# A change to a kernel

A Trainium2 kernel in Tile for eight cores. Each change is traced through the code before it is run; then its result is given, and at the end why.

## The inputs

From the reference program:

~~~python
D_MODEL = 1024
BATCH = 1
SEQ = 512
DEPTH = 1
DEC_BATCH = 1
DEC_SEQ = 512
PAST_LEN = 128
N_HEADS = 8
N_KV_HEADS = 2
Q_GROUP = N_HEADS // N_KV_HEADS
HEAD_DIM = 64
WINDOW = 128
ATTN_BLOCK = 128
ATTN_WIDTH = N_HEADS * HEAD_DIM
KV_WIDTH = N_KV_HEADS * HEAD_DIM
N_FOURIER_GROUPS = 8
FOURIER_GROUP_DIM = 64
FOURIER_WIDTH = N_FOURIER_GROUPS * FOURIER_GROUP_DIM
N_BRANCHES = 2
IN_WIDTH = FOURIER_WIDTH + ATTN_WIDTH + 2 * KV_WIDTH + N_BRANCHES * D_MODEL
PEER_HEADS = 8
PEER_NKEYS = 128
PEER_N_EXPERTS = PEER_NKEYS * PEER_NKEYS
PEER_TOPK = 16
PEER_KEY_DIM = 128
PEER_CHUNK = 128
PLE_DIM = 256
DEEPNORM_ALPHA = (2 * DEPTH) ** 0.25
DEEPNORM_BETA = (8 * DEPTH) ** -0.25
LN_EPS = 1e-5
NEG_INF = -1e30
kernel_name = 'hybrid_fnet_swa_peer_encoder'
_drawn_inputs = setup_float32
def setup_float32(seed: int = 0) -> dict:
    key = jax.random.key(0)
    ks = jax.random.split(key, 24)
    f32 = jnp.float32
    def nrm(k, shape, scale):
        return jax.random.normal(k, shape, f32) * scale
    return {
        'x_prompt': nrm(ks[0], (BATCH, SEQ, D_MODEL), 1.0),
        'x_sample': nrm(ks[1], (DEC_BATCH, DEC_SEQ, D_MODEL), 1.0),
        'p_prompt': nrm(ks[2], (DEPTH, BATCH, SEQ, PLE_DIM), 1.0),
        'p_sample': nrm(ks[3], (DEPTH, DEC_BATCH, DEC_SEQ, PLE_DIM), 1.0),
        'emb_ln_g': 1.0 + nrm(ks[4], (D_MODEL,), 0.02),
        'emb_ln_b': nrm(ks[5], (D_MODEL,), 0.02),
        'w_in': nrm(ks[6], (DEPTH, D_MODEL, IN_WIDTH), D_MODEL ** -0.5),
        'attn_sink': nrm(ks[7], (DEPTH, N_HEADS), 1.0),
        'w_fourier_out': nrm(ks[8], (DEPTH, FOURIER_WIDTH, D_MODEL), FOURIER_WIDTH ** -0.5),
        'w_attn_out': nrm(ks[9], (DEPTH, ATTN_WIDTH, D_MODEL), ATTN_WIDTH ** -0.5),
        'w_out': nrm(ks[10], (DEPTH, D_MODEL, D_MODEL), DEEPNORM_BETA * D_MODEL ** -0.5),
        'ln1_g': 1.0 + nrm(ks[11], (DEPTH, D_MODEL), 0.02),
        'ln1_b': nrm(ks[12], (DEPTH, D_MODEL), 0.02),
        'peer_w_q': nrm(ks[13], (DEPTH, D_MODEL, PEER_HEADS * 2 * PEER_KEY_DIM), D_MODEL ** -0.5),
        'peer_keys': nrm(ks[14], (DEPTH, PEER_HEADS, 2, PEER_NKEYS, PEER_KEY_DIM), PEER_KEY_DIM ** -0.5),
        'peer_u': nrm(ks[15], (DEPTH, PEER_N_EXPERTS, D_MODEL), D_MODEL ** -0.5),
        'peer_v': nrm(ks[16], (DEPTH, PEER_N_EXPERTS, D_MODEL), DEEPNORM_BETA),
        'ple_w_gate': nrm(ks[17], (DEPTH, D_MODEL, D_MODEL), D_MODEL ** -0.5),
        'ple_w_proj': nrm(ks[18], (DEPTH, PLE_DIM, D_MODEL), DEEPNORM_BETA * PLE_DIM ** -0.5),
        'ln2_g': 1.0 + nrm(ks[19], (DEPTH, D_MODEL), 0.02),
        'ln2_b': nrm(ks[20], (DEPTH, D_MODEL), 0.02),
    }
def setup_float32(seed=0):
    import zlib
    import numpy as np
    out = dict(_drawn_inputs(seed))
    spreads = {}
    factors = {'attn_sink': 6.114, 'ln2_g': 2.835, 'ln2_b': 2.949}
    for name, (base, spread) in spreads.items():
        noise = np.random.default_rng([zlib.crc32(name.encode()), seed]).standard_normal(out[name].shape)
        drawn = base * np.exp(spread * noise) if base else spread * noise
        out[name] = __import__('jax').numpy.asarray(drawn.astype(out[name].dtype))
    for name, factor in factors.items():
        out[name] = (out[name] * factor).astype(out[name].dtype)
    return out
def setup_inputs():
    return {k: jnp.asarray(v).astype(jnp.bfloat16) for k, v in setup_float32(0).items()}
~~~

## The kernel

This version passes the check below. Lines that stand in the diff are not repeated here, as marked.

~~~python
import numpy as np
import ml_dtypes
from concourse import mybir, bass
from concourse.kernels.custom_comms import mesh
BF = mybir.dt.bfloat16
F32 = mybir.dt.float32
I32 = mybir.dt.int32
AF = mybir.ActivationFunctionType
ALU = mybir.AluOpType
AX = mybir.AxisListType
RG = [list(range(8))]
ALPHA = 2 ** 0.25
# ... lines 13 to 18 stand in the diff
def _consts():
    bf = ml_dtypes.bfloat16
    S = 512
    n = np.arange(S)
    dft = np.zeros((4, 128, 4, 256), np.float64)
    csum = np.zeros((4, 128, 1), np.float32)
    dist = np.zeros((4, 128, 384), np.float64)
    for b in range(4):
        t = 128 * b + np.arange(128)
        for j in range(4):
            s = ((b + j) % 4) * 128 + np.arange(128)
            ang = 2 * np.pi * ((s[:, None] * t[None, :]) % S) / S
            dft[b, :, j, :128] = np.cos(ang) / np.sqrt(S)
            dft[b, :, j, 128:] = np.sin(ang) / np.sqrt(S)
        if b == 0:
            csum[b] = np.sqrt(S)
        rel = np.arange(128)[:, None] + 128 - np.arange(384)[None, :]
        kpos = (b - 1) * 128 + np.arange(384)[None, :]
        ok = (np.abs(rel) <= 128) & (kpos >= 0) & (kpos < S)
        dist[b] = np.where(ok, -np.abs(rel), -1e30)
    m = np.arange(64)
    ang = 2 * np.pi * np.outer(m, m) / 64
    cd = np.zeros((128, 128))
    sd = np.zeros((128, 128))
    for g in range(2):
        cd[g * 64:(g + 1) * 64, g * 64:(g + 1) * 64] = np.cos(ang) / 8
        sd[g * 64:(g + 1) * 64, g * 64:(g + 1) * 64] = -np.sin(ang) / 8
    eye = np.eye(128)
    slope = np.concatenate([eye * 2.0 ** -(h + 1) for h in range(NH)], axis=1)
# ... lines 48 to 63 stand in the diff
    with ExitStack() as st:
        pp = st.enter_context(tc.sbuf_pool(name="pp", bufs=1))
        psm = st.enter_context(tc.psum_pool(name="psm", bufs=6))
        pst = st.enter_context(tc.psum_pool(name="pst", bufs=2))
        def mm():
            return psm.tile([128, 512], F32, name="mm", tag="mm")
        def tr():
            return pst.tile([128, 1024], BF, name="tr", tag="tr")
        pack = pp.tile([128, 1536], BF, name="pack")
        ident = pack[:, 0:128]
        cdm = pack[:, 128:256]
# ... lines 75 to 81 stand in the diff
        g2 = pp.tile([128, 2, 1024], BF, name="g2")
        lnT = pp.tile([128, 32], F32, name="lnT")
        es = ExitStack()
        pa = es.enter_context(tc.sbuf_pool(name="pa", bufs=1))
        xs = [pa.tile([128, 1024], BF, name=f"xs{j}") for j in range(4)]
# ... lines 87 to 102 stand in the diff
            SC.dma_start(out=lnrow[8 * i:8 * i + 8, :], in_=ins[nme].rearrange("(k p) -> k p", p=128))
        for i, nme in enumerate(("ln1_g", "ln1_b")):
            SC.dma_start(out=lnrow[16 + 8 * i:24 + 8 * i, :], in_=ins[nme][0].rearrange("(k p) -> k p", p=128))
        w_in = ins["w_in"][0].rearrange("(k p) c -> p k c", p=128)
        slot1 = lambda nm: pp.tile([128, 16384], BF, name=nm, tag="slot1")
        slot2 = lambda nm: pp.tile([128, 10240], BF, name=nm, tag="slot2")
        slot3 = lambda nm: pp.tile([128, 16384], BF, name=nm, tag="slot3")
# ... lines 110 to 157 stand in the diff
        gT, bT, g1T, b1T = lnT[:, 0:8], lnT[:, 8:16], lnT[:, 16:24], lnT[:, 24:32]
        xT = {}
        for j in (0, 1, 3):
            pt = tr()
            for k in range(8):
                PE.transpose(pt[:, k * 128:(k + 1) * 128], xn[j][:, k * 128:(k + 1) * 128], ident)
            t = pa.tile([128, 8, 128], BF, name=f"xT{j}")
            for k in range(8):
                if k % 2:
                    V.tensor_scalar(out=t[:, k, :], in0=pt[:, k * 128:(k + 1) * 128], scalar1=gT[:, k:k + 1], scalar2=bT[:, k:k + 1], op0=ALU.mult, op1=ALU.add)
# ... lines 168 to 195 stand in the diff
            for k in range(8):
                PE.matmul(ps[:, c * 128:(c + 1) * 128], lhsT=wqkv[:, k, c * 128:(c + 1) * 128], rhs=xT[0][:, k, :], start=(k == 0), stop=(k == 7))
        SC.activation(out=qT[:].rearrange("p a b -> p (a b)"), in_=ps[:], func=AF.Copy, scale=0.125)
        kT = pa.tile([128, 2, 384], BF, name="kT")
        ps = mm()
        for s, j in enumerate((3, 0, 1)):
            for k in range(8):
                PE.matmul(ps[:, s * 128:(s + 1) * 128], lhsT=wqkv[:, k, 512:640], rhs=xT[j][:, k, :], start=(k == 0), stop=(k == 7))
        for kv in range(2):
            for hf in range(2):
                (V.tensor_copy if hf else SC.copy)(out=kT[hf * 64:hf * 64 + 64, kv, :], in_=ps[kv * 64:kv * 64 + 64, 0:384])
        vt = pa.tile([128, 3, 128], BF, name="vt")
        ps = mm()
        for s, j in enumerate((3, 0, 1)):
            for k in range(8):
                PE.matmul(ps[:, s * 128:(s + 1) * 128], lhsT=xT[j][:, k, :], rhs=wqkv[:, k, 640:768], start=(k == 0), stop=(k == 7))
        V.tensor_copy(vt[:].rearrange("p a b -> p (a b)"), ps[:, 0:384])
        psO = mm()
        rsum = pa.tile([128, 8], F32, name="rsum")
        negm = pa.tile([128, 8], F32, name="negm")
        mx = pa.tile([128, 8], F32, name="mx")
        for h in range(NH):
            c, half, kv = h // 2, h % 2, h // 4
            pr = slice(half * 64, half * 64 + 64)
            ps = mm()
            PE.matmul(ps[:, 0:384], lhsT=qT[pr, c, :], rhs=kT[pr, kv, :], start=True, stop=False)
            PE.matmul(ps[:, 0:384], lhsT=pack[:, 512 + h * 128:512 + (h + 1) * 128], rhs=dist[:], start=False, stop=True)
            V.tensor_reduce(out=mx[:, h:h + 1], in_=ps[:, 0:384], axis=AX.X, op=ALU.max)
            V.tensor_scalar(out=negm[:, h:h + 1], in0=mx[:, h:h + 1], scalar1=sink[:, h:h + 1], scalar2=-1.0, op0=ALU.max, op1=ALU.mult)
            pe_ = pa.tile([128, 384], BF, name=f"pexp{h % 2}")
            SC.activation(out=pe_[:], in_=ps[:, 0:384], func=AF.Exp, bias=negm[:, h:h + 1], accum_out=rsum[:, h:h + 1])
            pt = tr()
            for s in range(3):
                PE.transpose(pt[:, s * 128:(s + 1) * 128], pe_[:, s * 128:(s + 1) * 128], ident)
            pTt = pa.tile([128, 384], BF, name=f"pTt{h % 2}")
            nc.any.tensor_copy(pTt[:], pt[:, 0:384])
            for s in range(3):
                PE.matmul(psO[:, h * 64:(h + 1) * 64], lhsT=pTt[:, s * 128:(s + 1) * 128], rhs=vt[:, s, kv * 64:kv * 64 + 64], start=(s == 0), stop=(s == 2))
        es_ = pa.tile([128, 8], F32, name="es_")
        V.tensor_tensor(out=es_[:], in0=sink[:], in1=negm[:], op=ALU.add)
        SC.activation(out=es_[:], in_=es_[:], func=AF.Exp)
        V.tensor_tensor(out=es_[:], in0=es_[:], in1=rsum[:], op=ALU.add)
        V.reciprocal(es_[:], es_[:])
        ob = pa.tile([128, 8, 64], BF, name="ob")
        V.tensor_tensor(out=ob[:], in0=psO[:].rearrange("p (h d) -> p h d", h=8), in1=es_[:].unsqueeze(2).to_broadcast([128, 8, 64]), op=ALU.mult)
        pt = tr()
# ... lines 242 to 254 stand in the diff
            cs = slice(c * 512, (c + 1) * 512)
# ... lines 256 to 266 stand in the diff
        for k in range(8):
# ... lines 268 to 275 stand in the diff
            ps = mm()
            for k in range(8):
                PE.matmul(ps[:], lhsT=mgT[:, k, :], rhs=wout[:, k, cs], start=(k == 0), stop=(k == 7))
            V.scalar_tensor_tensor(out=y1[:, cs], in0=xr[:, cs], scalar=ALPHA, in1=ps[:], op0=ALU.mult, op1=ALU.add)
        rs1 = layer_stats(y1, "y1")
        xn1 = pa.tile([128, 1024], BF, name="xn1", tag="mg")
        V.tensor_scalar(out=xn1[:], in0=y1[:], scalar1=rs1[:, 0:1], scalar2=rs1[:, 1:2], op0=ALU.mult, op1=ALU.add)
        pt = tr()
        for k in range(8):
            PE.transpose(pt[:, k * 128:(k + 1) * 128], xn1[:, k * 128:(k + 1) * 128], ident)
        for k in range(8):
            if k % 2:
                V.tensor_scalar(out=x1T[:, k, :], in0=pt[:, k * 128:(k + 1) * 128], scalar1=g1T[:, k:k + 1], scalar2=b1T[:, k:k + 1], op0=ALU.mult, op1=ALU.add)
            else:
                SC.activation(out=x1T[:, k, :], in_=pt[:, k * 128:(k + 1) * 128], func=AF.Identity, scale=g1T[:, k:k + 1], bias=b1T[:, k:k + 1])
        mesh.tile_mesh_allgather_device(tc, xall[:], x1T[:], "R p k t -> S p R k t", replica_groups=RG)
        GP.tensor_tensor(out=base[:], in0=xn1[:], in1=gb[:, 2, :], op=ALU.mult)
        GP.tensor_tensor(out=base[:], in0=base[:], in1=gb[:, 3, :], op=ALU.add)
# ... lines 294 to 310 stand in the diff
            kt = pb.tile([128, 1024], BF, name="kt", tag="unat", bufs=3)
            SY.dma_start(out=kt[:].rearrange("p (l d) -> p l d", l=8), in_=kd[:, c * 8:(c + 1) * 8, :])
# ... lines 313 to 331 stand in the diff
        qh = tk[:, 8192:10240].rearrange("p (a b) -> p a b", a=16)
        ql = tk[:, 10240:12288].rearrange("p (a b) -> p a b", a=16)
        msk = pb.tile([128, 2], I32, name="msk")
        V.memset(msk[:, 0:1], -128)
        V.memset(msk[:, 1:2], -16384)
        for c4 in range(4):
            ps = mm()
            for c in range(4):
                for k in range(8):
                    PE.matmul(ps[:, c * 128:(c + 1) * 128], lhsT=wq[:, k, (c4 * 4 + c) * 128:(c4 * 4 + c + 1) * 128], rhs=x1T[:, k, :], start=(k == 0), stop=(k == 7))
            SC.copy(out=qh[:, c4 * 4:(c4 + 1) * 4, :].rearrange("p a b -> p (a b)"), in_=ps[:])
            V.tensor_tensor(out=ql[:, c4 * 4:(c4 + 1) * 4, :].rearrange("p a b -> p (a b)"), in0=ps[:], in1=qh[:, c4 * 4:(c4 + 1) * 4, :].rearrange("p a b -> p (a b)"), op=ALU.subtract)
            ps2 = mm()
            for c in range(4):
                PE.matmul(ps2[:, c * 128:(c + 1) * 128], lhsT=qh[:, c4 * 4 + c, :], rhs=keysT[:, c4 * 4 + c, :], start=True, stop=False)
                PE.matmul(ps2[:, c * 128:(c + 1) * 128], lhsT=ql[:, c4 * 4 + c, :], rhs=keysT[:, c4 * 4 + c, :], start=False, stop=True)
            V.scalar_tensor_tensor(out=pk[:, c4 * 4:(c4 + 1) * 4, :].bitcast(I32), in0=ps2[:].rearrange("p (a b) -> p a b", a=4).bitcast(I32), scalar=msk[:, 0:1],
                                   in1=iotai[:].unsqueeze(1).to_broadcast([128, 4, 128]), op0=ALU.bitwise_and, op1=ALU.bitwise_or)
        tkv = lambda off, n, a: tk[:, off:off + 2 * n].bitcast(F32).rearrange("p (a b) -> p a b", a=a)
        t16 = pb.tile([128, 8, 2, 16], F32, name="t16")
        for l in range(16):
            h, p_ = l // 2, l % 2
            V.max(out=t16[:, h, p_, 0:8], in_=pk[:, l, :])
            V.match_replace(out=pk2[:, l, :], in_to_replace=t16[:, h, p_, 0:8], in_values=pk[:, l, :], imm_value=-3.0e38)
            V.max(out=t16[:, h, p_, 8:16], in_=pk2[:, l, :])
        i1s = pb.tile([128, 8, 16], I32, name="i1s")
        i2s = pb.tile([128, 8, 16], I32, name="i2s")
        V.tensor_scalar(out=i1s[:], in0=t16[:, :, 0, :].bitcast(I32), scalar1=127, scalar2=7, op0=ALU.bitwise_and, op1=ALU.logical_shift_left)
        V.tensor_scalar(out=i2s[:], in0=t16[:, :, 1, :].bitcast(I32), scalar1=127, scalar2=None, op0=ALU.bitwise_and)
        td = tkv(15488, 256, 16)
        tf = t16[:].rearrange("p h q k -> p (h q) k")
        V.tensor_tensor(out=td, in0=tf, in1=tf[:, :, 0:1].to_broadcast([128, 16, 16]), op=ALU.subtract)
        tdv = td.rearrange("p (h q) k -> p h q k", q=2)
        V.tensor_scalar(out=tdv[:, :, 1, :], in0=tdv[:, :, 1, :], scalar1=-SHIFT, scalar2=None, op0=ALU.add)
        cand = tkv(12288, 400, 8)
        cidx = tkv(13088, 400, 8).bitcast(I32)
        groups = []
        off = 0
        for a, nb in ((0, 16), (1, 8), (2, 5), (3, 4), (4, 3)):
            groups.append((off, slice(a, a + 1), slice(0, nb), nb))
            off += nb
        groups.append((off, slice(5, 16), slice(0, 1), 11))
        off += 11
        groups.append((off, slice(5, 8), slice(1, 2), 3))
        for off, sa, sb, n in groups:
            os_ = slice(off, off + n)
            V.tensor_tensor(out=cand[:, :, os_], in0=tdv[:, :, 0, sa].to_broadcast([128, 8, n]), in1=tdv[:, :, 1, sb].to_broadcast([128, 8, n]), op=ALU.add)
            V.tensor_tensor(out=cidx[:, :, os_], in0=i1s[:, :, sa].to_broadcast([128, 8, n]), in1=i2s[:, :, sb].to_broadcast([128, 8, n]), op=ALU.bitwise_or)
        fs = pb.tile([128, 8, 16], F32, name="fs")
        cand2 = tkv(13888, 400, 8)
        def top16(src):
            for h in range(8):
                V.max(out=fs[:, h, 0:8], in_=src[:, h, :])
                V.match_replace(out=cand2[:, h, :], in_to_replace=fs[:, h, 0:8], in_values=src[:, h, :], imm_value=-3.0e38)
                V.max(out=fs[:, h, 8:16], in_=cand2[:, h, :])
        top16(cand)
        drop = tkv(14688, 400, 8)
        V.tensor_tensor(out=drop, in0=cand, in1=fs[:, :, 15:16].to_broadcast([128, 8, 50]), op=ALU.is_lt)
        V.scalar_tensor_tensor(out=cand.bitcast(I32), in0=cand.bitcast(I32), scalar=msk[:, 1:2], in1=cidx, op0=ALU.bitwise_and, op1=ALU.bitwise_or)
        V.scalar_tensor_tensor(out=cand, in0=drop, scalar=-1.0e30, in1=cand, op0=ALU.mult, op1=ALU.add)
        top16(cand)
        ge = pb.tile([128, 8, 16], F32, name="ge")
        SC.activation(out=ge[:], in_=fs[:], func=AF.Exp, bias=SHIFT)
        gs_ = pb.tile([128, 8], F32, name="gs_")
        V.tensor_reduce(out=gs_[:], in_=ge[:], axis=AX.X, op=ALU.add)
        V.reciprocal(gs_[:], gs_[:])
        rt = pb.tile([128, 3, 128], BF, name="rt")
        V.tensor_tensor(out=rt[:, 0, :].rearrange("p (h k) -> p h k", h=8), in0=ge[:], in1=gs_[:].unsqueeze(2).to_broadcast([128, 8, 16]), op=ALU.mult)
        ei = pb.tile([128, 2, 128], I32, name="ei")
        fsi = fs[:].rearrange("p h k -> p (h k)").bitcast(I32)
        V.tensor_scalar(out=ei[:, 0, :], in0=fsi, scalar1=16383, scalar2=7, op0=ALU.bitwise_and, op1=ALU.logical_shift_right)
        V.tensor_scalar(out=ei[:, 1, :], in0=fsi, scalar1=127, scalar2=None, op0=ALU.bitwise_and)
        V.tensor_copy(rt[:, 1:3, :], ei[:])
# ... lines 405 to 473 stand in the diff
~~~

## The check

Each version is built for the chip and then run in the instruction-level simulator with its race detector on. The run must end, and the outputs must be finite and agree with the reference within bounds. A version can fail by a data race, a semaphore race, a deadlock, NaN or inf, wrong values, a read of memory that it has not written, or a refusal by the build. The simulator fills memory that was never written with NaN and refuses most reads of bytes that still belong to an earlier tile. Tile gives a tile its slot at its first write; tiles of one tag take their slots in the order in which the code first writes them, while other ready work may be reordered; a deadlock over slots is found when the kernel is built.

## Change 1, to the kernel above

~~~diff
--- before.py
+++ after.py
@@ -13,6 +13,7 @@
 EPS = 1e-5
 NH = 8
 SHIFT = 2.0 ** -6
+TB = 16
 def input_shard_spec():
     ax = ("core_a", "core_b", "hbm")
     return {"peer_u": (None, ax, None), "peer_v": (None, ax, None)}
@@ -48,16 +49,20 @@
     iota = np.broadcast_to(np.arange(128)[None, :], (128, 128))
     pack = np.concatenate([eye, cd, sd, iota, slope], axis=1)
     return (dft.reshape(4, 128, 1024).astype(bf), csum, dist.astype(bf), pack.astype(bf),
-            np.ascontiguousarray(iota).astype(np.int32))
+            np.ascontiguousarray(iota).astype(np.int32),
+            np.broadcast_to(np.eye(8)[:, None, :], (8, 128, 8)).astype(np.float32).copy(),
+            np.broadcast_to(np.arange(128)[None, :, None], (128, 128, TB)).reshape(128, 128 * TB).astype(bf))
 def kernel(tc, ins, outs):
     nc = tc.nc
     V, SC, PE, GP, SY = nc.vector, nc.scalar, nc.tensor, nc.gpsimd, nc.sync
-    dft_np, csum_np, dist_np, pack_np, iota_np = _consts()
+    dft_np, csum_np, dist_np, pack_np, iota_np, sel_np, iotax_np = _consts()
     dft_d = nc.inline_tensor(dft_np, name="dft_c")
     csum_d = nc.inline_tensor(csum_np, name="csum_c")
     dist_d = nc.inline_tensor(dist_np, name="dist_c")
     pack_d = nc.inline_tensor(pack_np, name="pack_c")
     iota_d = nc.inline_tensor(iota_np, name="iota_c")
+    sel_d = nc.inline_tensor(sel_np, name="sel_c")
+    iotax_d = nc.inline_tensor(iotax_np, name="iotax_c")
     pid = nc.sync.partition_id()
     blk = nc.sync.snap(pid % 4)
     from contextlib import ExitStack
@@ -75,7 +80,6 @@
         sdm = pack[:, 256:384]
         iotab = pack[:, 384:512]
         iotai = pp.tile([128, 128], I32, name="iotai")
-        uT = pp.tile([128, 16, 8, 128], BF, name="uT")
         xall = pp.tile([128, 8, 8, 128], BF, name="xall")
         base = pp.tile([128, 1024], F32, name="base")
         x1T = pp.tile([128, 8, 128], BF, name="x1T")
@@ -87,16 +91,14 @@
         pT = pp.tile([128, 2, 128], BF, name="pT")
         pin = pa.tile([128, 256], BF, name="pin")
         with tc.If(pid < 4) as cmp:
-            for j in range(4):
+            for j in (0, 1, 3, 2):
                 SY.dma_start(out=xs[j][:], in_=ins["x_prompt"][0, bass.ds(((blk + j) % 4) * 128, 128), :])
             SY.dma_start(out=pin[:], in_=ins["p_prompt"][0, 0, bass.ds(blk * 128, 128), :])
         with cmp.Else():
-            for j in range(4):
+            for j in (0, 1, 3, 2):
                 SY.dma_start(out=xs[j][:], in_=ins["x_sample"][0, bass.ds(((blk + j) % 4) * 128, 128), :])
             SY.dma_start(out=pin[:], in_=ins["p_sample"][0, 0, bass.ds(blk * 128, 128), :])
         SC.dma_start(out=pack[:], in_=pack_d[:, :])
-        dft = pa.tile([128, 4, 256], BF, name="dft")
-        SY.dma_start(out=dft[:].rearrange("p a b -> p (a b)"), in_=dft_d[bass.ds(blk, 1), :, :].rearrange("o p c -> p (o c)"))
         gb = pa.tile([128, 4, 1024], BF, name="gb")
         lnrow = pa.tile([32, 128], BF, name="lnrow")
         for i, nme in enumerate(("emb_ln_g", "emb_ln_b")):
@@ -110,48 +112,53 @@
         w2 = slot2("w2")
         wf = w2[:, 0:4096].rearrange("p (k c) -> p k c", k=8)
         wqkv = w2[:, 4096:10240].rearrange("p (k c) -> p k c", k=8)
-        SY.dma_start(out=wf, in_=w_in[:, :, 0:512])
         SY.dma_start(out=wqkv, in_=w_in[:, :, 512:1280])
         dist = pa.tile([128, 384], BF, name="dist")
         SY.dma_start(out=dist[:], in_=dist_d[bass.ds(blk, 1), :, :].rearrange("o p c -> p (o c)"))
         csum = pa.tile([128, 1], F32, name="csum")
         SY.dma_start(out=csum[:], in_=csum_d[bass.ds(blk, 1), :, :].rearrange("o p c -> p (o c)"))
+        dft = pa.tile([128, 4, 256], BF, name="dft")
+        SY.dma_start(out=dft[:].rearrange("p a b -> p (a b)"), in_=dft_d[bass.ds(blk, 1), :, :].rearrange("o p c -> p (o c)"))
+        SY.dma_start(out=wf, in_=w_in[:, :, 0:512])
         w1 = slot1("wg")
         wg = w1[:].rearrange("p (k c) -> p k c", k=8)
-        SY.dma_start(out=wg, in_=w_in[:, :, 1280:3328])
+        for c in range(4):
+            SY.dma_start(out=wg[:, :, c * 512:(c + 1) * 512], in_=w_in[:, :, 1280 + c * 512:1792 + c * 512])
         w3 = slot3("w3")
         wfo = w3[:, 0:4096].rearrange("p (k c) -> p k c", k=4)
         wao = w3[:, 4096:8192].rearrange("p (k c) -> p k c", k=4)
         wout = w3[:, 8192:16384].rearrange("p (k c) -> p k c", k=8)
         sink = pa.tile([128, 8], BF, name="sink")
         SC.dma_start(out=sink[:], in_=ins["attn_sink"][0:1, :].to_broadcast([128, 8]))
-        for i, nme in enumerate(("emb_ln_g", "emb_ln_b")):
-            SC.dma_start(out=gb[:, i, :], in_=ins[nme][:].unsqueeze(0).to_broadcast([128, 1024]))
         SY.dma_start(out=wfo, in_=ins["w_fourier_out"][0].rearrange("(k p) c -> p k c", p=128))
         SY.dma_start(out=wao, in_=ins["w_attn_out"][0].rearrange("(k p) c -> p k c", p=128))
         SY.dma_start(out=wout, in_=ins["w_out"][0].rearrange("(k p) c -> p k c", p=128))
+        for i, nme in enumerate(("emb_ln_g", "emb_ln_b")):
+            SY.dma_start(out=gb[:, i, :], in_=ins[nme][:].unsqueeze(0).to_broadcast([128, 1024]))
+        sel = pp.tile([128, 8], F32, name="sel")
+        SY.dma_start(out=sel[:], in_=sel_d[bass.ds(pid, 1), :, :].rearrange("o p c -> p (o c)"))
         for i, nme in enumerate(("ln1_g", "ln1_b", "ln2_g", "ln2_b")):
             SY.dma_start(out=(gb[:, 2 + i, :] if i < 2 else g2[:, i - 2, :]), in_=ins[nme][0:1, :].to_broadcast([128, 1024]))
         SC.dma_start(out=iotai[:], in_=iota_d[:, :])
         mhalf = pp.tile([128, 1], F32, name="mhalf")
         V.memset(mhalf[:], -0.5)
-        def layer_stats(x, tagp):
-            s6 = pp.tile([128, 2, 6], F32, name="s6" + tagp)
+        def layer_stats(x, tagp, m=128):
+            s6 = pp.tile([m, 2, 6], F32, name="s6" + tagp)
             for h in range(2):
                 V.bn_stats(out=s6[:, h, :], in_=x[:, h * 512:(h + 1) * 512])
-            mv = pp.tile([128, 2], F32, name="mv" + tagp)
+            mv = pp.tile([m, 2], F32, name="mv" + tagp)
             V.bn_aggr(out=mv[:], in_=s6[:].rearrange("p a b -> p (a b)"))
-            rs = pp.tile([128, 2], F32, name="rs" + tagp)
+            rs = pp.tile([m, 2], F32, name="rs" + tagp)
             V.tensor_scalar(out=mv[:, 1:2], in0=mv[:, 1:2], scalar1=EPS, scalar2=None, op0=ALU.add)
-            GP.tensor_tensor(out=rs[:, 0:1], in0=mv[:, 1:2], in1=mhalf[:], op=ALU.pow)
+            GP.tensor_tensor(out=rs[:, 0:1], in0=mv[:, 1:2], in1=mhalf[0:m, :], op=ALU.pow)
             V.scalar_tensor_tensor(out=rs[:, 1:2], in0=mv[:, 0:1], scalar=-1.0, in1=rs[:, 0:1], op0=ALU.mult, op1=ALU.mult)
             return rs
-        xn = []
-        for j in range(4):
+        xn = {}
+        for j in (0, 1, 3, 2):
             rs = layer_stats(xs[j], f"x{j}")
             t = pa.tile([128, 1024], BF, name=f"xn{j}")
             V.tensor_scalar(out=t[:], in0=xs[j][:], scalar1=rs[:, 0:1], scalar2=rs[:, 1:2], op0=ALU.mult, op1=ALU.add)
-            xn.append(t)
+            xn[j] = t
         pt = tr()
         PE.transpose(pt[:, 0:32], lnrow[:], ident[0:32, 0:32])
         V.tensor_copy(lnT[:], pt[:, 0:32])
@@ -168,28 +175,6 @@
                 else:
                     SC.activation(out=t[:, k, :], in_=pt[:, k * 128:(k + 1) * 128], func=AF.Identity, scale=gT[:, k:k + 1], bias=bT[:, k:k + 1])
             xT[j] = t
-        yT = pa.tile([128, 8, 256], BF, name="yT")
-        for k in range(8):
-            ps = mm()
-            for j in range(4):
-                PE.matmul(ps[:, 0:256], lhsT=xn[j][:, k * 128:(k + 1) * 128], rhs=dft[:, j, :], start=(j == 0), stop=(j == 3))
-            if k % 2:
-                V.tensor_scalar(out=yT[:, k, :], in0=ps[:, 0:256], scalar1=gT[:, k:k + 1], scalar2=None, op0=ALU.mult)
-            else:
-                SC.activation(out=yT[:, k, :], in_=ps[:, 0:256], func=AF.Copy, scale=gT[:, k:k + 1])
-        V.scalar_tensor_tensor(out=yT[:, :, 0], in0=bT, scalar=csum[:, 0:1], in1=yT[:, :, 0], op0=ALU.mult, op1=ALU.add)
-        zT = pa.tile([128, 4, 256], BF, name="zT")
-        for c in range(4):
-            ps = mm()
-            for k in range(8):
-                PE.matmul(ps[:, 0:256], lhsT=wf[:, k, c * 128:(c + 1) * 128], rhs=yT[:, k, :], start=(k == 0), stop=(k == 7))
-            V.tensor_copy(zT[:, c, :], ps[:, 0:256])
-        fT = pa.tile([128, 4, 128], BF, name="fT")
-        ps = mm()
-        for c in range(4):
-            PE.matmul(ps[:, c * 128:(c + 1) * 128], lhsT=cdm, rhs=zT[:, c, 0:128], start=True, stop=False)
-            PE.matmul(ps[:, c * 128:(c + 1) * 128], lhsT=sdm, rhs=zT[:, c, 128:256], start=False, stop=True)
-        V.tensor_copy(fT[:].rearrange("p a b -> p (a b)"), ps[:])
         qT = pa.tile([128, 4, 128], BF, name="qT")
         ps = mm()
         for c in range(4):
@@ -242,13 +227,35 @@
         oT = pa.tile([128, 4, 128], BF, name="oT")
         for c in range(4):
             PE.transpose(pt[:, c * 128:(c + 1) * 128], ob[:].rearrange("p h d -> p (h d)")[:, c * 128:(c + 1) * 128], ident)
-        V.tensor_copy(oT[:].rearrange("p a b -> p (a b)"), pt[:, 0:512])
-        sg = pa.tile([128, 2048], BF, name="sg")
-        for c in range(4):
+        V.tensor_scalar(out=oT[:].rearrange("p a b -> p (a b)"), in0=pt[:, 0:512], scalar1=0.5, scalar2=None, op0=ALU.mult)
+        yT = pa.tile([128, 8, 256], BF, name="yT")
+        for k in range(8):
             ps = mm()
+            for j in range(4):
+                PE.matmul(ps[:, 0:256], lhsT=xn[j][:, k * 128:(k + 1) * 128], rhs=dft[:, j, :], start=(j == 0), stop=(j == 3))
+            if k % 2:
+                V.tensor_scalar(out=yT[:, k, :], in0=ps[:, 0:256], scalar1=gT[:, k:k + 1], scalar2=None, op0=ALU.mult)
+            else:
+                SC.activation(out=yT[:, k, :], in_=ps[:, 0:256], func=AF.Copy, scale=gT[:, k:k + 1])
+        V.scalar_tensor_tensor(out=yT[:, :, 0], in0=bT, scalar=csum[:, 0:1], in1=yT[:, :, 0], op0=ALU.mult, op1=ALU.add)
+        zT = pa.tile([128, 4, 256], BF, name="zT")
+        for c in range(4):
+            ps = mm()
+            for k in range(8):
+                PE.matmul(ps[:, 0:256], lhsT=wf[:, k, c * 128:(c + 1) * 128], rhs=yT[:, k, :], start=(k == 0), stop=(k == 7))
+            V.tensor_copy(zT[:, c, :], ps[:, 0:256])
+        fT = pa.tile([128, 4, 128], BF, name="fT")
+        ps = mm()
+        for c in range(4):
+            PE.matmul(ps[:, c * 128:(c + 1) * 128], lhsT=cdm, rhs=zT[:, c, 0:128], start=True, stop=False)
+            PE.matmul(ps[:, c * 128:(c + 1) * 128], lhsT=sdm, rhs=zT[:, c, 128:256], start=False, stop=True)
+        V.tensor_scalar(out=fT[:].rearrange("p a b -> p (a b)"), in0=ps[:], scalar1=0.5, scalar2=None, op0=ALU.mult)
+        sg = pa.tile([128, 2048], F32, name="sg")
+        for c in range(4):
+            ps = mm()
             for k in range(8):
                 PE.matmul(ps[:], lhsT=xT[0][:, k, :], rhs=wg[:, k, c * 512:(c + 1) * 512], start=(k == 0), stop=(k == 7))
-            SC.activation(out=sg[:, c * 512:(c + 1) * 512], in_=ps[:], func=AF.Sigmoid)
+            SC.activation(out=sg[:, c * 512:(c + 1) * 512], in_=ps[:], func=AF.Tanh, scale=0.5)
         mg = pa.tile([128, 1024], BF, name="mg")
         mt = pa.tile([128, 2, 512], BF, name="mt")
         for c in range(2):
@@ -256,11 +263,11 @@
             psf = mm()
             for k in range(4):
                 PE.matmul(psf[:], lhsT=fT[:, k, :], rhs=wfo[:, k, cs], start=(k == 0), stop=(k == 3))
-            V.tensor_tensor(out=mt[:, c, :], in0=psf[:], in1=sg[:, cs], op=ALU.mult)
+            V.scalar_tensor_tensor(out=mt[:, c, :], in0=sg[:, cs], scalar=1.0, in1=psf[:], op0=ALU.add, op1=ALU.mult)
             psa = mm()
             for k in range(4):
                 PE.matmul(psa[:], lhsT=oT[:, k, :], rhs=wao[:, k, cs], start=(k == 0), stop=(k == 3))
-            V.tensor_tensor(out=mg[:, cs], in0=psa[:], in1=sg[:, 1024 + c * 512:1536 + c * 512], op=ALU.mult)
+            V.scalar_tensor_tensor(out=mg[:, cs], in0=sg[:, 1024 + c * 512:1536 + c * 512], scalar=1.0, in1=psa[:], op0=ALU.add, op1=ALU.mult)
             V.tensor_tensor(out=mg[:, cs], in0=mg[:, cs], in1=mt[:, c, :], op=ALU.add)
         pt = tr()
         mgT = pa.tile([128, 8, 128], BF, name="mgT", tag="xT1")
@@ -268,8 +275,8 @@
             PE.transpose(pt[:, k * 128:(k + 1) * 128], mg[:, k * 128:(k + 1) * 128], ident)
         V.tensor_copy(mgT[:].rearrange("p a b -> p (a b)"), pt[:])
         xr = pa.tile([128, 1024], F32, name="xr")
-        GP.tensor_tensor(out=xr[:], in0=xn[0][:], in1=gb[:, 0, :], op=ALU.mult)
-        GP.tensor_tensor(out=xr[:], in0=xr[:], in1=gb[:, 1, :], op=ALU.add)
+        V.tensor_tensor(out=xr[:], in0=xn[0][:], in1=gb[:, 0, :], op=ALU.mult)
+        V.tensor_tensor(out=xr[:], in0=xr[:], in1=gb[:, 1, :], op=ALU.add)
         y1 = xr
         for c in range(2):
             cs = slice(c * 512, (c + 1) * 512)
@@ -294,17 +301,17 @@
         pt = tr()
         for k in range(2):
             PE.transpose(pt[:, k * 128:(k + 1) * 128], pin[:, k * 128:(k + 1) * 128], ident)
-        V.tensor_copy(pT[:].rearrange("p a b -> p (a b)"), pt[:, 0:256])
+        V.tensor_scalar(out=pT[:].rearrange("p a b -> p (a b)"), in0=pt[:, 0:256], scalar1=0.5, scalar2=None, op0=ALU.mult)
         es.close()
-        pb = st.enter_context(tc.sbuf_pool(name="pb", bufs=1))
+        pb = st.enter_context(tc.sbuf_pool(name="pb", bufs=1, reuse_waits="tile"))
         wq = slot1("wq")[:].rearrange("p (k c) -> p k c", k=8)
         pq = ins["peer_w_q"][0].rearrange("(k p) c -> p k c", p=128)
         for c in range(4):
             SY.dma_start(out=wq[:, :, c * 512:(c + 1) * 512], in_=pq[:, :, c * 512:(c + 1) * 512])
         kd = ins["peer_keys"][0].rearrange("h q n d -> n (h q) d")
-        ply = slot2("ply")
-        plg = ply[:, 0:8192].rearrange("p (k c) -> p k c", k=8)
-        plp = ply[:, 8192:10240].rearrange("p (k c) -> p k c", k=2)
+        gr0 = slot2("gr0")
+        plg = pb.tile([128, 8192], BF, name="plg", tag="gr1")[:].rearrange("p (k c) -> p k c", k=8)
+        plp = gr0[:, 8192:10240].rearrange("p (k c) -> p k c", k=2)
         keysT = pb.tile([128, 16, 128], BF, name="keysT")
         for c in range(2):
             pt = tr()
@@ -313,19 +320,6 @@
             for k in range(8):
                 PE.transpose(pt[:, k * 128:(k + 1) * 128], kt[:, k * 128:(k + 1) * 128], ident)
             V.tensor_copy(keysT[:, c * 8:(c + 1) * 8, :].rearrange("p a b -> p (a b)"), pt[:])
-        un = ins["peer_u"][0].rearrange("(l p) d -> l p d", p=128)
-        for l in range(16):
-            ut = pb.tile([128, 1024], BF, name="unat", bufs=3)
-            SY.dma_start(out=ut[:], in_=un[l])
-            pt = tr()
-            for k in range(8):
-                PE.transpose(pt[:, k * 128:(k + 1) * 128], ut[:, k * 128:(k + 1) * 128], ident)
-            if l % 2:
-                V.tensor_copy(uT[:, l, :, :].rearrange("p a b -> p (a b)"), pt[:])
-            else:
-                SC.copy(out=uT[:, l, :, :].rearrange("p a b -> p (a b)"), in_=pt[:])
-        SY.dma_start(out=plg, in_=ins["ple_w_gate"][0].rearrange("(k p) c -> p k c", p=128))
-        SY.dma_start(out=plp, in_=ins["ple_w_proj"][0].rearrange("(k p) c -> p k c", p=128))
         tk = slot3("tk")
         pk = tk[:, 0:4096].bitcast(F32).rearrange("p (a b) -> p a b", a=16)
         pk2 = tk[:, 4096:8192].bitcast(F32).rearrange("p (a b) -> p a b", a=16)
@@ -405,69 +399,102 @@
         pt = tr()
         for k in range(3):
             PE.transpose(pt[:, k * 128:(k + 1) * 128], rt[:, k, :], ident)
-        rT = pb.tile([128, 3, 128], F32, name="rT")
+        rT = pb.tile([128, 3, 128], BF, name="rT")
         V.tensor_copy(rT[:].rearrange("p a b -> p (a b)"), pt[:, 0:384])
+        def DENSE():
+            un = ins["peer_u"][0].rearrange("(l p) d -> l p d", p=128)
+            for l in range(16):
+                ut = pb.tile([128, 1024], BF, name="unat", bufs=3)
+                SY.dma_start(out=ut[:], in_=un[l])
+                pt = tr()
+                for k in range(8):
+                    PE.transpose(pt[:, k * 128:(k + 1) * 128], ut[:, k * 128:(k + 1) * 128], ident)
+                uT = pp.tile([128, 8, 128], BF, name="uT", tag="uT", bufs=7)
+                SC.copy(out=uT[:].rearrange("p a b -> p (a b)"), in_=pt[:])
+                for hh in range(2):
+                    ps = mm()
+                    for k in range(8):
+                        PE.matmul(ps[:], lhsT=uT[:, k, :], rhs=xall[:, hh * 4:(hh + 1) * 4, k, :], start=(k == 0), stop=(k == 7))
+                    SC.activation(out=Ab[:, l, hh * 4:(hh + 1) * 4, :].rearrange("p a b -> p (a b)"), in_=ps[:], func=AF.Gelu)
         Ab = pb.tile([128, 16, 8, 128], BF, name="Ab")
-        for l in range(16):
-            for hh in range(2):
+        SY.dma_start(out=plg, in_=ins["ple_w_gate"][0].rearrange("(k p) c -> p k c", p=128))
+        SY.dma_start(out=plp, in_=ins["ple_w_proj"][0].rearrange("(k p) c -> p k c", p=128))
+        def PLE():
+            for c in range(2):
+                pg = pb.tile([128, 512], F32, name="pg")
+                cs = slice(c * 512, (c + 1) * 512)
                 ps = mm()
                 for k in range(8):
-                    PE.matmul(ps[:], lhsT=uT[:, l, k, :], rhs=xall[:, hh * 4:(hh + 1) * 4, k, :], start=(k == 0), stop=(k == 7))
-                SC.activation(out=Ab[:, l, hh * 4:(hh + 1) * 4, :].rearrange("p a b -> p (a b)"), in_=ps[:], func=AF.Gelu)
-        for c in range(2):
-            pg = pb.tile([128, 512], F32, name="pg")
-            cs = slice(c * 512, (c + 1) * 512)
-            ps = mm()
-            for k in range(8):
-                PE.matmul(ps[:], lhsT=x1T[:, k, :], rhs=plg[:, k, cs], start=(k == 0), stop=(k == 7))
-            SC.activation(out=pg[:], in_=ps[:], func=AF.Sigmoid)
-            ps = mm()
-            for k in range(2):
-                PE.matmul(ps[:], lhsT=pT[:, k, :], rhs=plp[:, k, cs], start=(k == 0), stop=(k == 1))
-            V.tensor_tensor(out=pg[:], in0=ps[:], in1=pg[:], op=ALU.mult)
-            V.scalar_tensor_tensor(out=base[:, cs], in0=base[:, cs], scalar=ALPHA, in1=pg[:], op0=ALU.mult, op1=ALU.add)
+                    PE.matmul(ps[:], lhsT=x1T[:, k, :], rhs=plg[:, k, cs], start=(k == 0), stop=(k == 7))
+                SC.activation(out=pg[:], in_=ps[:], func=AF.Tanh, scale=0.5)
+                ps = mm()
+                for k in range(2):
+                    PE.matmul(ps[:], lhsT=pT[:, k, :], rhs=plp[:, k, cs], start=(k == 0), stop=(k == 1))
+                V.scalar_tensor_tensor(out=pg[:], in0=pg[:], scalar=1.0, in1=ps[:], op0=ALU.add, op1=ALU.mult)
+                V.scalar_tensor_tensor(out=base[:, cs], in0=base[:, cs], scalar=ALPHA, in1=pg[:], op0=ALU.mult, op1=ALU.add)
+        iotax = pb.tile([128, 128, TB], BF, name="iotax")
+        SY.dma_start(out=iotax[:].rearrange("p a b -> p (a b)"), in_=iotax_d[:, :])
         NQ = 4
         TQ = 128 // NQ
-        Gs = slot3("Gs")[:].rearrange("p (h s l t) -> p h s l t", h=NQ, s=8, l=16)
-        Grx = slot2("Grx")
+        gx = slot3("gx")
+        Grx = [gr0]
+        Grs = []
+        n = 0
         for q in range(NQ):
-            Gr = Grx[:, (q % 2) * 4096:(q % 2 + 1) * 4096].rearrange("p (s f) -> p s f", s=8)
-            for tq in range(TQ // 4):
-                ps = mm()
-                for i in range(4):
-                    t = q * TQ + tq * 4 + i
-                    oh1 = pb.tile([128, 128], BF, name="oh1", bufs=6)
-                    oh2 = pb.tile([128, 128], BF, name="oh2", bufs=6)
-                    V.tensor_scalar(out=oh1[:], in0=iotab, scalar1=rT[:, 1, t:t + 1], scalar2=rT[:, 0, t:t + 1], op0=ALU.is_equal, op1=ALU.mult)
-                    V.tensor_scalar(out=oh2[:], in0=iotab, scalar1=rT[:, 2, t:t + 1], scalar2=None, op0=ALU.is_equal)
-                    PE.matmul(ps[:, i * 128:(i + 1) * 128], lhsT=oh2[:], rhs=oh1[:], start=True, stop=True)
-                SC.copy(out=Gs[:, q, :, :, tq * 4:tq * 4 + 4].rearrange("p s l t -> p t (s l)"), in_=ps[:].rearrange("p (t e) -> p t e", t=4))
-            mesh.tile_mesh_alltoall_device(tc, Gr, Gs[:, q].rearrange("p s l t -> p s (l t)"), replica_groups=RG)
-            for r in range(8):
-                gv = Gr[:, r, :].rearrange("p (l t) -> p l t", l=16)
-                V.tensor_tensor(out=Ab[:, :, r, q * TQ:(q + 1) * TQ], in0=Ab[:, :, r, q * TQ:(q + 1) * TQ], in1=gv, op=ALU.mult)
+            if q == 2:
+                PLE()
+                Grx.append(pb.tile([128, 8192], BF, name="gr1"))
+            Gr = Grx[q // 2][:, (q % 2) * 4096:(q % 2 + 1) * 4096].rearrange("p (s f) -> p s f", s=8)
+            Gs = gx[:, (q % 2) * 4096:(q % 2 + 1) * 4096].rearrange("p (s l t) -> p s l t", s=8, l=16)
+            for tb in range(TQ // TB):
+                o = 8192 + (n % 2) * 4096
+                n += 1
+                oh1 = gx[:, o:o + 2048].rearrange("p (i t) -> p i t", t=TB)
+                oh2 = gx[:, o + 2048:o + 4096].rearrange("p (i t) -> p i t", t=TB)
+                ts = slice(q * TQ + tb * TB, q * TQ + (tb + 1) * TB)
+                bc = lambda j: rT[:, j, ts].unsqueeze(1).to_broadcast([128, 128, TB])
+                V.tensor_tensor(out=oh1, in0=iotax[:], in1=bc(1), op=ALU.is_equal)
+                V.tensor_tensor(out=oh1, in0=oh1, in1=bc(0), op=ALU.mult)
+                V.tensor_tensor(out=oh2, in0=iotax[:], in1=bc(2), op=ALU.is_equal)
+                for t4 in range(TB // 4):
+                    ps = mm()
+                    for i in range(4):
+                        PE.matmul(ps[:, i * 128:(i + 1) * 128], lhsT=oh2[:, :, t4 * 4 + i], rhs=oh1[:, :, t4 * 4 + i], start=True, stop=True)
+                    tq = tb * TB + t4 * 4
+                    SC.copy(out=Gs[:, :, :, tq:tq + 4].rearrange("p s l t -> p t (s l)"), in_=ps[:].rearrange("p (t e) -> p t e", t=4))
+            mesh.tile_mesh_alltoall_device(tc, Gr, Gs.rearrange("p s l t -> p s (l t)"), replica_groups=RG)
+            Grs.append(Gr)
+        DENSE()
+        for r in range(8):
+            for q in range(NQ):
+                gv = Grs[q][:, r, :].rearrange("p (l t) -> p l t", l=16)
+                av = Ab[:, :, r, q * TQ:(q + 1) * TQ]
+                V.tensor_tensor(out=av, in0=av, in1=gv, op=ALU.mult)
         vsb = slot1("vsb")[:].rearrange("p (l d) -> p l d", l=16)
         SY.dma_start(out=vsb, in_=ins["peer_v"][0].rearrange("(l p) d -> p l d", p=128))
         fin = slot3("fin")
-        for dh in range(2):
-            Os = fin[:, dh * 4096:(dh + 1) * 4096].rearrange("p (s d) -> p s d", s=8)
-            for r in range(8):
-                ps = mm()
+        o0, n = 0, 0
+        for grp in ([0, 1, 2], [3, 4, 5], [6], [7]):
+            ng = len(grp)
+            Os = fin[:, 3072 * (n % 2):3072 * (n % 2) + 1024 * ng].rearrange("p (c d) -> p c d", c=ng)
+            for c, r in enumerate(grp):
+                p0, p1 = mm(), mm()
                 for l in range(16):
-                    PE.matmul(ps[:], lhsT=Ab[:, l, r, :], rhs=vsb[:, l, dh * 512:(dh + 1) * 512], start=(l == 0), stop=(l == 15))
-                if r % 2:
-                    V.tensor_copy(Os[:, r, :], ps[:])
-                else:
-                    SC.copy(out=Os[:, r, :], in_=ps[:])
-            c_ = pb.tile([128, 512], BF, name=f"cm{dh}")
-            mesh.tile_mesh_reducescatter_device(tc, c_[:], Os, "R p S d -> S p d", replica_groups=RG)
-            V.tensor_tensor(out=base[:, dh * 512:(dh + 1) * 512], in0=base[:, dh * 512:(dh + 1) * 512], in1=c_[:], op=ALU.add)
-        rs2 = layer_stats(base, "y2")
-        yb = pb.tile([128, 1024], BF, name="yb", tag="unat", bufs=3)
-        V.tensor_scalar(out=yb[:], in0=base[:], scalar1=rs2[:, 0:1], scalar2=rs2[:, 1:2], op0=ALU.mult, op1=ALU.add)
-        V.tensor_tensor(out=yb[:], in0=yb[:], in1=g2[:, 0, :], op=ALU.mult)
-        V.tensor_tensor(out=yb[:], in0=yb[:], in1=g2[:, 1, :], op=ALU.add)
-        yall = fin[:, 8192:16384].rearrange("p (r d) -> p r d", r=8)
-        mesh.tile_mesh_allgather_device(tc, yall, yb[:], "R p d -> S p R d", replica_groups=RG)
-        for s in range(2):
-            (SY if s else SC).dma_start(out=outs[s][0].rearrange("(r p) d -> p r d", p=128), in_=yall[:, s * 4:(s + 1) * 4, :])
+                    for dh, ps in enumerate((p0, p1)):
+                        PE.matmul(ps[:], lhsT=Ab[:, l, r, :], rhs=vsb[:, l, dh * 512:(dh + 1) * 512], start=(l == 0), stop=(l == 15))
+                for dh, ps in enumerate((p0, p1)):
+                    V.scalar_tensor_tensor(out=Os[:, c, dh * 512:(dh + 1) * 512], in0=base[:, dh * 512:(dh + 1) * 512], scalar=sel[:, r:r + 1], in1=ps[:], op0=ALU.mult, op1=ALU.add)
+            yr = pb.tile([16 * ng, 1024], BF, name="yr", tag="yr", bufs=2)
+            mesh.tile_mesh_reducescatter_device(tc, yr[:], Os, "R (S p) c d -> S (c p) d", replica_groups=RG)
+            m = 16 * ng
+            rs2 = layer_stats(yr[:], f"o{n}", m)
+            yb = pb.tile([m, 1024], BF, name="yb", tag="yb", bufs=2)
+            V.tensor_scalar(out=yb[:], in0=yr[:], scalar1=rs2[:, 0:1], scalar2=rs2[:, 1:2], op0=ALU.mult, op1=ALU.add)
+            V.tensor_tensor(out=yb[:], in0=yb[:], in1=g2[0:m, 0, :], op=ALU.mult)
+            V.tensor_tensor(out=yb[:], in0=yb[:], in1=g2[0:m, 1, :], op=ALU.add)
+            ya = fin[:, 6144 + 1024 * o0:6144 + 1024 * (o0 + ng)].rearrange("p (c d) -> p c d", c=ng)
+            mesh.tile_mesh_allgather_device(tc, ya, yb[:], "R (c p) d -> S (R p) c d", sizes=dict(c=ng), replica_groups=RG)
+            for c, r in enumerate(grp):
+                SY.dma_start(out=outs[r // 4][0, (r % 4) * 128:(r % 4 + 1) * 128, :], in_=ya[:, c, :])
+            o0 += ng
+            n += 1
~~~

### Trace

1. Hunks in diff order.
   - `TB = 16`, and two constants `sel_np` (8,128,8) F32 and `iotax_np` (128, 2048) bf16, with their inline tensors.
   - The resident `uT` (32768 B per partition) leaves `pp`.
   - Loads are reordered; the `dft`, `wf` and `gb` loads move, and `wg` is loaded in four parts. `sel` is added.
   - `layer_stats` takes `m`; `xn` becomes a dict.
   - The Fourier block moves behind attention. Sigmoid becomes Tanh with halves folded into `oT`, `fT`, `pT`; `sg` becomes F32. `xr` moves from GP to V.
   - `pb` gets `reuse_waits="tile"`. `plg` moves to tag `gr1`, `plp` into `gr0` (tag slot2).
   - The `peer_u` transposes move into `DENSE`, with `uT` at 7 slots; `PLE` becomes a function.
   - One-hots are built 16 tokens at a time inside `gx` (slot3); `Gr` is kept for all four q.
   - Output: four groups of reduce-scatter, layer norm on 16·ng rows, and all-gather.

2. Constants. `np.eye(8)[:, None, :]` broadcast gives sel[pid, p, r] = 1 only where r = pid. `iotax_np` holds i at [p, i, t], and its 2048 columns match `"p a b -> p (a b)"` of [128,128,16]. `sel` is loaded from SY, the engine whose `partition_id()` made `pid`. Both tiles are written under their own names before their first read.

3. Early loads. Is any input read without a load? `xn[2]` is filled since the loop order is (0, 1, 3, 2). `dft`, `wf`, `csum` and `gb` 0 and 1 are all still issued before the code that reads them. `wg` parts: c=0 covers 1280:1792, c=3 covers 2816:3328, together 2048 columns. None is missing.

4. Gates. sigmoid(z) = 0.5(1+tanh(z/2)). `oT` and `fT` carry 0.5 and the product is `(sg + 1) * ps`. `pT` carries 0.5 for PLE. Each such V instruction has one PSUM tensor (`psf`, `psa`, `ps`) and one SBUF tensor, which the Trainium skill's PSUM page permits. The arithmetic closes.

5. Attention and Fourier order on PSUM. `psO` is held for eight heads while one `ps` per head comes from the other mm slots; 6 mm plus 2 tr banks make 8. `yT` now follows `oT`, and nothing in attention reads `yT`, `zT` or `fT`. The first reader of `fT` is `psf`, later. `mgT` reuses tag `xT1`, whose last read is in the `vt` matmuls. This closes.

6. Tags over time.
   - slot2: `w2`, then `gr0`, first written by the `plp` DMA; the last `w2` read is the `zT` matmuls, earlier in the code.
   - slot3: `w3`, `tk`, `gx`, `fin`; `gx` is first written by `V.tensor_tensor(out=oh1...`, after every `tk` access (the last candidate work precedes `rt`).
   - gr1: `plg`, then `gr1`. Could the second wait for a reader that stands behind it? `PLE()` runs at q = 2 before `Grx.append(...)`, and the q = 2 all-to-all is `gr1`'s first write, so `plg`'s readers come first.
   - `gr0` holds q = 0, 1 in 0:8192 and `plp` in 8192:10240; the ranges are disjoint.
   - slot1: `wg`, `wq`, `vsb`, in that order. No cycle.

7. One-hot loop, q = 0, tb = 0: Gs at 0:4096, oh1 at 8192:10240, oh2 at 10240:12288, ts = 0:16. tb = 1: o = 12288, ending at 16384, the tile's width. q = 1: Gs 4096:8192. q = 3, tb = 1: ts = 112:128. q = 2 rewrites Gs 0:4096, which the q = 0 all-to-all read; it is the same tile, so the write-after-read is tracked. `rT` as bf16 is exact: indices up to 127, and the weight was already bf16 in `rt`. `bc(j)` is [128,128,16], matching `iotax`. `lhsT=oh2[:, :, t]` steps 16 elements along the partition, which dim 0 leaves alone, so the operand is legal. The result is [i2, i1], as before.

8. Copy into Gs: `ps` viewed "p (t e)" has e = i1 = s·16 + l. The output "p s l t -> p t (s l)" has strides 512 and 32, so (s l) merges. tq runs 0, 4, 8, 12, then 16 to 28. All 32 columns are written before the all-to-all.

9. `DENSE` reads `Ab`, bound after the `def` but before the call. `uT` is [128,8,128]; its 8 transposes fill one tr bank of 2048 B. l = 0..15 with 7 uT slots: l = 7 reuses the slot of l = 0 after its 16 matmuls, which need only `xall` and mm slots. mm order is code order, and all mm tiles from before the call are released by copies that do not need `DENSE`. Afterwards `av` takes 32 columns for each r and q: all 8·128 columns are multiplied once, with `Grs[q]` still live.

10. Space, since `plg`, `iotax`, `yr` and `yb` were added.
    - pp: 3072+512+16384+4096+2048+4096+128+512 = 30848; slots 32768+20480+32768 = 86016; uT 7·2048 = 14336; about 1200 for statistics, `sel` and `mhalf`. Sum near 132420.
    - pb: keysT 4096, unat 6144, msk 32, t16 1024, i1s+i2s 1024, fs+ge 1024, gs_ 32, rt 768, ei 1024, rT 768, Ab 32768, pg 2048, iotax 4096, gr1 16384, yr 4096, yb 4096 = 79424.
    - Together near 211850 B, against 208 KiB = 212992 B on the skill's SBUF page. About 1.1 KB remains. This fits if the mesh calls hold no SBUF of their own; their bodies are not printed. The pa phase is smaller: its tiles come to roughly 66 KB.

11. Output groups. n = 0: Os 0:3072, n = 1: 3072:6144, n = 2: 0:1024, n = 3: 3072:4096. ya: 6144:9216, 9216:12288, 12288:13312, 13312:14336. All lie inside 16384 and apart from Os. `p0` and `p1` are separate mm banks, so their interleaved accumulation groups do not clear one another. Only the owner adds `base`, because `sel` is 1 there and 0 elsewhere; base is finite and final after `PLE`.

12. Reduce-scatter `"R (S p) c d -> S (c p) d"` gives 16·ng rows: 48, 48, 16, 16, equal to `yr`. Row c·16+p on core S is token S·16+p of block grp[c]. The gather "S (R p) c d" returns partition R·16+p, so the token order is restored, and block r goes to `outs[r // 4]` rows (r % 4)·128. Does moving c into partitions break the DMA rule that partitions come from dim 0? The split is done inside the mesh routine, which is not printed; `sizes=dict(c=ng)` supplies the one ambiguous factor.

13. Normalisation on m rows: `mhalf[0:m, :]`, `g2[0:m, ...]`, `s6` and `mv` all start at partition 0, so no quadrant mismatch arises. Names o0..o3 are distinct. Layer norm is per row and needs all 1024 columns, which `yr` has. `base` is now rounded to bf16 inside one partial; that is an error of bf16 size on values that end as bf16, alongside partials already in bf16.

14. Pool turnover: `reuse_waits="tile"` changes only how pb waits for pa. After `es.close()` no printed line reads a pa tile: `xn1`, `gb`, `pin` are read before it, and `pT`, `x1T`, `base`, `lnT` live in pp. Nothing readable is lost.

15. Weighing. No step found a fault. The tightest place is the SBUF sum of step 10, closed by the total under about 208 KiB. The riskiest new access is the c-in-partition scatter of step 12, closed by the matching row maps of the scatter and gather patterns. Forecast: the version passes; a build refusal over space is the main residual risk.

Verdict before the run: it passes the check (chance of passing: 75 in 100).

### Result

The version passed the check.

## Why change 1 passed

A near version deadlocked:

~~~text
concourse.bass_interp.DeadlockException: Deadlock detected!
Tile Grx_1118 (needed by I-1175, InstRemoteDMABroadcastHostgenTriggerAnt from custom_comms/mesh.py::135) is waiting for a slot of tag 'slot2' of pool 'pp' (bufs=1); all of that tag's slots are held by ply_764.
Tile tr_1659 (needed by I-1660, InstMatmult from kernel.py::411) is waiting for a slot of tag 'tr' (without tag= or offset=, a tile's tag is its name) of pool 'pst' (bufs=2); all of that tag's slots are held by tr_1593, tr_1626.
[cut]
~~~

From that version to this one:

~~~diff
--- before.py
+++ after.py
@@ -310,7 +310,7 @@
             SY.dma_start(out=wq[:, :, c * 512:(c + 1) * 512], in_=pq[:, :, c * 512:(c + 1) * 512])
         kd = ins["peer_keys"][0].rearrange("h q n d -> n (h q) d")
-        ply = slot2("ply")
-        plg = ply[:, 0:8192].rearrange("p (k c) -> p k c", k=8)
-        plp = ply[:, 8192:10240].rearrange("p (k c) -> p k c", k=2)
+        gr0 = slot2("gr0")
+        plg = pb.tile([128, 8192], BF, name="plg", tag="gr1")[:].rearrange("p (k c) -> p k c", k=8)
+        plp = gr0[:, 8192:10240].rearrange("p (k c) -> p k c", k=2)
         keysT = pb.tile([128, 16, 128], BF, name="keysT")
         for c in range(2):
@@ -420,4 +420,17 @@
         SY.dma_start(out=plg, in_=ins["ple_w_gate"][0].rearrange("(k p) c -> p k c", p=128))
         SY.dma_start(out=plp, in_=ins["ple_w_proj"][0].rearrange("(k p) c -> p k c", p=128))
+        def PLE():
+            for c in range(2):
+                pg = pb.tile([128, 512], F32, name="pg")
+                cs = slice(c * 512, (c + 1) * 512)
+                ps = mm()
+                for k in range(8):
+                    PE.matmul(ps[:], lhsT=x1T[:, k, :], rhs=plg[:, k, cs], start=(k == 0), stop=(k == 7))
+                SC.activation(out=pg[:], in_=ps[:], func=AF.Tanh, scale=0.5)
+                ps = mm()
+                for k in range(2):
+                    PE.matmul(ps[:], lhsT=pT[:, k, :], rhs=plp[:, k, cs], start=(k == 0), stop=(k == 1))
+                V.scalar_tensor_tensor(out=pg[:], in0=pg[:], scalar=1.0, in1=ps[:], op0=ALU.add, op1=ALU.mult)
+                V.scalar_tensor_tensor(out=base[:, cs], in0=base[:, cs], scalar=ALPHA, in1=pg[:], op0=ALU.mult, op1=ALU.add)
         iotax = pb.tile([128, 128, TB], BF, name="iotax")
         SY.dma_start(out=iotax[:].rearrange("p a b -> p (a b)"), in_=iotax_d[:, :])
@@ -425,8 +438,11 @@
         TQ = 128 // NQ
         gx = slot3("gx")
-        Grx = [slot2("Grx"), pb.tile([128, 8192], BF, name="Gry")]
+        Grx = [gr0]
         Grs = []
         n = 0
         for q in range(NQ):
+            if q == 2:
+                PLE()
+                Grx.append(pb.tile([128, 8192], BF, name="gr1"))
             Gr = Grx[q // 2][:, (q % 2) * 4096:(q % 2 + 1) * 4096].rearrange("p (s f) -> p s f", s=8)
             Gs = gx[:, (q % 2) * 4096:(q % 2 + 1) * 4096].rearrange("p (s l t) -> p s l t", s=8, l=16)
@@ -455,16 +471,4 @@
                 av = Ab[:, :, r, q * TQ:(q + 1) * TQ]
                 V.tensor_tensor(out=av, in0=av, in1=gv, op=ALU.mult)
-        for c in range(2):
-            pg = pb.tile([128, 512], F32, name="pg")
-            cs = slice(c * 512, (c + 1) * 512)
-            ps = mm()
-            for k in range(8):
-                PE.matmul(ps[:], lhsT=x1T[:, k, :], rhs=plg[:, k, cs], start=(k == 0), stop=(k == 7))
-            SC.activation(out=pg[:], in_=ps[:], func=AF.Tanh, scale=0.5)
-            ps = mm()
-            for k in range(2):
-                PE.matmul(ps[:], lhsT=pT[:, k, :], rhs=plp[:, k, cs], start=(k == 0), stop=(k == 1))
-            V.scalar_tensor_tensor(out=pg[:], in0=pg[:], scalar=1.0, in1=ps[:], op0=ALU.add, op1=ALU.mult)
-            V.scalar_tensor_tensor(out=base[:, cs], in0=base[:, cs], scalar=ALPHA, in1=pg[:], op0=ALU.mult, op1=ALU.add)
         vsb = slot1("vsb")[:].rearrange("p (l d) -> p l d", l=16)
         SY.dma_start(out=vsb, in_=ins["peer_v"][0].rearrange("(l p) d -> p l d", p=128))
~~~

The easiest place to break was the turnover of slot2 and the new tag `gr1`. The rules, stated under "The check", are that Tile gives a slot at first write and that tiles of one tag are first written in code order.

In the near version `ply` held slot2 until the PLE matmuls had read `plg` and `plp`, and those stood after `DENSE`. The q = 0 all-to-all wrote `Grx`, also slot2, so it had to wait for them. The message says so: `Grx_1118` waits on a slot held by `ply_764`.

Likely return path: q = 2 copies into `gx[:, 0:4096]`, which q = 0's all-to-all must read first. Those copies block, and q = 2 needs 8 mm tiles with 6 slots, so later PLE and `DENSE` mm tiles cannot start. The message shows `DENSE`'s transpose stuck on tag `tr`; the full ring is cut.

Here `gr0` is one tile: `plp` lies in 8192:10240 and q = 0 and 1 receive into 0:8192, so they wait for no slot release by PLE. `plg` moves to tag `gr1`, and `PLE()` stands before `Grx.append(pb.tile([128, 8192], BF, name="gr1"))`. Its readers therefore come before that tag's next first write, at q = 2.

On a chip. No chip run of this version is shown, and a pass in the simulator leaves that open.

The trace in hindsight. Step 6 decided it: it asked whether `gr1`'s second tile could wait for a reader behind it, closed that with `PLE()` before the append, and noted the disjoint ranges of `gr0`. It did not follow the path through q = 2's copies and the 6 mm slots, which step 7 and step 9 only touch.

The recount of step 10 agrees: pb is 79424 B, the total is near 211850 B, about 1 KB below about 208 KiB.

Steps 10 and 12 rested on unprinted mesh bodies, and step 14 on a reading of `reuse_waits="tile"`. The pass settles, for the build and simulator, the space doubt, the scatter's row map and the pool turnover. No second fault was named.

To carry over. When a change gives a weight tile's slot to a receive buffer, check that every reader of the weights stands before the buffer's first write, or that both live in one tile at disjoint ranges. Check also whether those readers need PSUM slots held by work that waits for the receive.
